# A change to a kernel

A Trainium2 kernel in raw Bass. Each change is traced through the code before it is run; then its result is given, and at the end why.

## The inputs

From the reference program:

~~~python
D_MODEL = 1024
BATCH = 1
SEQ = 256
DEPTH = 2
N_MIXERS = 2
DIFF_HEAD_DIM = 64
DIFF_HEADS = D_MODEL // (2 * DIFF_HEAD_DIM)
MOBA_HEAD_DIM = 64
MOBA_HEADS = D_MODEL // MOBA_HEAD_DIM
MOBA_BLOCK = 256
MOBA_TOPK = 3
Q_BLOCK = 128
MOBA_Q_CHUNK = 16
D_FF = 2816
N_EXPERTS = 8
TOP_K_EXPERTS = 2
D_EXPERT = 3584
NORM_EPS = 1e-6
SUBLN_EPS = 1e-5
N_DIFF_LAYERS = (DEPTH + 1) // 2
N_MOBA_LAYERS = DEPTH // 2
kernel_name = 'hybrid_diffattn_moba_moe_trunk'
_drawn_inputs = setup_inputs
def setup_inputs(seed: int = 0) -> dict:
    key = jax.random.key(seed)
    ks = jax.random.split(key, 18)
    D = D_MODEL
    nrm = jax.random.normal
    return {
        'x': nrm(ks[0], (BATCH, SEQ, D), jnp.float32),
        'norm_mix': 1.0 + 0.02 * nrm(ks[1], (DEPTH, D), jnp.float32),
        'norm_ffn': 1.0 + 0.02 * nrm(ks[2], (DEPTH, D), jnp.float32),
        'diff_w_qkv': nrm(ks[3], (N_DIFF_LAYERS, D, 3 * D), jnp.float32) * D ** -0.5,
        'diff_w_o': nrm(ks[4], (N_DIFF_LAYERS, D, D), jnp.float32) * D ** -0.5,
        'diff_lambda': 0.1 * nrm(ks[5], (N_DIFF_LAYERS, 4, DIFF_HEAD_DIM), jnp.float32),
        'diff_subln': 1.0 + 0.02 * nrm(ks[6], (N_DIFF_LAYERS, 2 * DIFF_HEAD_DIM), jnp.float32),
        'moba_w_qkv': nrm(ks[7], (N_MOBA_LAYERS, D, 3 * D), jnp.float32) * D ** -0.5,
        'moba_w_o': nrm(ks[8], (N_MOBA_LAYERS, D, D), jnp.float32) * D ** -0.5,
        'ffn_w_gate': nrm(ks[9], (N_DIFF_LAYERS, D, D_FF), jnp.float32) * D ** -0.5,
        'ffn_w_up': nrm(ks[10], (N_DIFF_LAYERS, D, D_FF), jnp.float32) * D ** -0.5,
        'ffn_w_down': nrm(ks[11], (N_DIFF_LAYERS, D_FF, D), jnp.float32) * D_FF ** -0.5,
        'moe_router': nrm(ks[12], (N_MOBA_LAYERS, D, N_EXPERTS), jnp.float32) * D ** -0.5,
        'moe_w_gate': nrm(ks[13], (N_MOBA_LAYERS, N_EXPERTS, D, D_EXPERT), jnp.float32) * D ** -0.5,
        'moe_w_up': nrm(ks[14], (N_MOBA_LAYERS, N_EXPERTS, D, D_EXPERT), jnp.float32) * D ** -0.5,
        'moe_w_down': nrm(ks[15], (N_MOBA_LAYERS, N_EXPERTS, D_EXPERT, D), jnp.float32) * D_EXPERT ** -0.5,
        'final_norm': 1.0 + 0.02 * nrm(ks[16], (D,), jnp.float32),
    }
def setup_inputs(seed=0):
    import zlib
    import numpy as np
    out = dict(_drawn_inputs(seed))
    spreads = {}
    factors = {}
    for name, (base, spread) in spreads.items():
        noise = np.random.default_rng([zlib.crc32(name.encode()), seed]).standard_normal(out[name].shape)
        drawn = base * np.exp(spread * noise) if base else spread * noise
        out[name] = __import__('jax').numpy.asarray(drawn.astype(out[name].dtype))
    for name, factor in factors.items():
        out[name] = (out[name] * factor).astype(out[name].dtype)
    return out
~~~

## The kernel

This version passes the check below. Parts that the changes do not touch are left out, as marked.

~~~python
import math
from contextlib import ExitStack
import numpy as np
import concourse.bass as bass
from concourse import mybir
F32 = mybir.dt.float32
F32R = mybir.dt.float32r
I32 = mybir.dt.int32
U32 = mybir.dt.uint32
ALU = mybir.AluOpType
ACT = mybir.ActivationFunctionType
AX = mybir.AxisListType
P = 128
GROUP = 512
RING = 7
HL = 6
AHEAD = 5
GS = 8
# ... lines 19 to 22 left out
def trunk(nc, x, norm_mix, norm_ffn, diff_w_qkv, diff_w_o, diff_lambda, diff_subln, moba_w_qkv, moba_w_o,
          ffn_w_gate, ffn_w_up, ffn_w_down, moe_router, moe_w_gate, moe_w_up, moe_w_down, final_norm, out):
    _, T, D = x.shape
    TB = T // P
    KD = D // P
    FF = ffn_w_gate.shape[2]
    E, DE = moe_w_gate.shape[1], moe_w_gate.shape[3]
    W = 512
# ... lines 31 to 33 left out
    PAIRS = D // P
    UNITS = PAIRS * TB
    EPS, SUB_EPS, SUB = 1e-6, 1e-5, 1.0 - (0.8 - 0.6 * math.exp(0.0))
    LAM_INIT = 0.8 - 0.6 * math.exp(0.0)
# ... lines 38 to 41 left out
    slots = []
    def cols(w, k, c, n):
        return w[0].rearrange("(k p) n -> p k n", p=P)[:, :, c:c + n]
    def rows(w, r, n):
        return w[0][r:r + n, :].rearrange("(g p) n -> p g n", p=P)
# ... lines 47 to 53 stand in the diff
            slots.append((rows(wo, r, W), GS))
        if layer == 0:
# ... lines 56 to 58 left out
            for c in range(NF + 1):
# ... lines 60 to 64 left out
                if c > 0:
                    down_slot[c - 1] = len(slots)
                    slots.append((rows(ffn_w_down, (c - 1) * W, width[c - 1]), width[c - 1] // P * D // GROUP))
# ... lines 68 to 73 stand in the diff
    dve_upto = [n - pool_upto[n] for n in range(NG + 1)]
    item_slots = [("gate", 0), ("up", 0)]
# ... lines 76 to 82 left out
    with ExitStack() as ctx:
        def sb(name, shape, dt=F32, stack=ctx):
            return stack.enter_context(nc.sbuf_tensor(name, shape, dt))
        def sem(name):
            return ctx.enter_context(nc.semaphore(name))
        ring = sb("ring", [P, RING, SLOT])
        whi = sb("whi", [P, HL, GROUP], F32R)
        wlo = sb("wlo", [P, HL, GROUP], F32R)
        xhi = sb("xhi", [P, KD, T], F32R)
        xlo = sb("xlo", [P, KD, T], F32R)
        res = sb("res", [P, TB, D])
        rowbuf = sb("rowbuf", [P, TB, D])
        rt = sb("rt", [P, KD, E])
        expert_no = sb("expert_no", [P, E])
        ident = sb("ident", [P, P])
        ones = sb("ones", [P, P])
        before = sb("before", [P, P])
        slotno = sb("slotno", [P, P])
        gain_rows = sb("gain_rows", [40, P])
        gain_cols = sb("gain_cols", [P, 40])
        small = sb("small", [P, 16])
        ssq = sb("ssq", [P, 5, TB])
        rstd = sb("rstd", [P, 5, TB])
        q_scale = sb("q_scale", [P, 2, PAIRS])
# ... lines 107 to 109 left out
        prob_inv = sb("prob_inv", [P, 2, UNITS, 2])
        mix = sb("mix", [P, UNITS])
        head_ssq = sb("head_ssq", [P, TB, PAIRS])
        head_rstd = sb("head_rstd", [P, TB, PAIRS])
        attn = ExitStack()
        qT = sb("qT", [P, PAIRS, T], F32, attn)
        kT = sb("kT", [P, PAIRS, T], F32, attn)
        val = sb("val", [P, TB, D], F32, attn)
        probs = sb("probs", [P, 2, 2, T], F32, attn)
        lam = probs[:, 0, 0, :].rearrange("p (a d) -> p a d", a=4)
        lam_prod = probs[:, 0, 1, 0:64]
        junk = sb("junk", [P, P], F32, attn)
        probsT = sb("probsT", [P, 2, 4, P], F32, attn)
# ... lines 123 to 125 left out
        gain = hid[:, :, :].rearrange("p b n -> p (b n)")
# ... lines 127 to 156 left out
        extra_f = sb("extra_f", [P, 4])
        extra = sb("extra", [P, 4], I32)
# ... lines 159 to 166 stand in the diff
        hi_done = sem("hi_done")
        lo_dve = sem("lo_dve")
        lo_pool = sem("lo_pool")
        group_used = sem("group_used")
        consts = sem("consts")
        ones_set = sem("ones_set")
        gains_T = sem("gains_T")
        gains_set = sem("gains_set")
        lam_exp = sem("lam_exp")
        lam_dot = sem("lam_dot")
# ... lines 177 to 179 left out
        turn_done = sem("turn_done")
# ... lines 181 to 186 stand in the diff
        mixed = sem("mixed")
        probT_done = sem("probT_done")
        probT_out = sem("probT_out")
        pv_done = sem("pv_done")
        o_done = sem("o_done")
        o_ssq = sem("o_ssq")
# ... lines 193 to 224 left out
        m_hlo = sem("m_hlo")
# ... lines 226 to 231 stand in the diff
            return ring[:, s % RING, g * GROUP:(g + 1) * GROUP]
        def wait_group(eng, n):
            if by_pool[n]:
                eng.wait_ge(lo_pool, pool_upto[n + 1])
            else:
                eng.wait_ge(lo_dve, dve_upto[n + 1])
# ... lines 238 to 246 left out
        def wait_item_group(eng, i, m):
# ... lines 248 to 250 left out
            else:
# ... lines 252 to 262 stand in the diff
                    sp.wait_ge(lo_pool, pool_upto[n])
                dst = ring[:, s % RING, 0:groups * GROUP].rearrange("p (k n) -> p k n", n=src.shape[2])
                sp.dma_start(dst, src).then_inc(slot_full[s % RING], 16)
# ... lines 266 to 275 left out
            def item(e):
                for j, (kind, c) in enumerate(item_slots):
# ... lines 278 to 280 left out
                    else:
                        w = moe_w_gate if kind == "gate" else moe_w_up
                        src = w[0][e, :, c * W:(c + 1) * W].rearrange("(k p) n -> p k n", p=P)
# ... lines 284 to 293 left out
            for tb in range(TB):
                sp.wait_ge(out_rows, tb + 1)
                sp.dma_start(out[0, tb * P:(tb + 1) * P, :], rowbuf[:, tb, :]).then_inc(stored, 16)
# ... lines 297 to 307 stand in the diff
                    s, g = group_of[m]
                    if g == 0:
                        act.wait_ge(slot_full[s % RING], 16 * (s // RING + 1))
                    if m >= HL:
                        act.wait_ge(group_used, m - HL + 1)
                    nc.scalar.copy(whi[:, m % HL, :], ring_group(s, g)).then_inc(hi_done, 1)
                split[0] = max(split[0], min(n, NG))
            def square_sums(norm, arrived):
                for tb in range(TB):
# ... lines 317 to 336 stand in the diff
                keys = (u % TB + 1) * P
                if u >= 2:
# ... lines 339 to 386 stand in the diff
                square_sums(2 * layer + 1, lambda tb: (res_done, 2 * TB * layer + tb + 1))
                if layer == 0:
                    build(2)
                    for c in range(NF):
                        w = width[c]
                        split_to(first_group[gate_slot[c] + 1] + AHEAD)
                        act.wait_ge(group_used, first_group[gate_slot[c] + 1])
                        nc.scalar.activation(hid[:, :, 0:w], psA[:, :, 0:w], ACT.Silu).then_inc(silu_done, 1)
                        last = down_slot[c - 1] if c else up_slot[c]
# ... lines 396 to 450 left out
        def _(pool):
            links = [0]
            def link(ins):
                links[0] += 1
                ins.then_inc(chain_pool, 1)
                pool.wait_ge(chain_pool, links[0])
# ... lines 457 to 476 left out
            def halve_to(n):
                for m in range(halved[0], min(n, NG)):
                    if by_pool[m]:
                        s, g = group_of[m]
                        pool.wait_ge(hi_done, m + 1)
                        nc.gpsimd.tensor_tensor(wlo[:, m % HL, :], ring_group(s, g), f(whi[:, m % HL, :]),
                                                ALU.subtract).then_inc(lo_pool, 1)
                halved[0] = max(halved[0], min(n, NG))
            def root(norm):
                for tb in range(TB):
                    pool.wait_ge(ssq_done, TB * norm + tb + 1)
                    at = rstd[:, norm, tb:tb + 1]
# ... lines 489 to 496 stand in the diff
                nc.gpsimd.tensor_tensor(at, at, halfneg[:, 0:PAIRS], ALU.pow).then_inc(o_rstd, 1)
            halve_to(first_group[first_slot["ffn", 0]] + HL)
# ... lines 499 to 515 left out
        def _(dve):
            links = [0]
            def link(ins):
                links[0] += 1
                ins.then_inc(chain_dve, 1)
                dve.wait_ge(chain_dve, links[0])
            halved = [0]
            def halve_to(n):
                for m in range(halved[0], min(n, NG)):
                    if not by_pool[m]:
                        s, g = group_of[m]
                        dve.wait_ge(hi_done, m + 1)
# ... lines 528 to 557 stand in the diff
                keys = (u % TB + 1) * P
# ... lines 559 to 565 stand in the diff
                ins.then_inc(min_done, 1)
            def combine(u):
                keys = (u % TB + 1) * P
                dve.wait_ge(exp_done, u + 1)
                link(nc.vector.reciprocal(prob_inv[:, 0, u, :], prob_sum[:, 0, u, :]))
                link(nc.vector.tensor_scalar(mix[:, u:u + 1], prob_sum[:, 0, u, 0:1], prob_inv[:, 0, u, 1:2],
                                             small[:, 4:5], ALU.mult, ALU.mult))
# ... lines 573 to 604 stand in the diff
            for layer in range(2):
                for pair in range(PAIRS):
# ... lines 607 to 654 stand in the diff
                for tb, ps in enumerate((psA, psB)):
# ... lines 656 to 662 stand in the diff
                    halve_to(first_group[up_slot[c] + 1] + AHEAD)
                    dve.wait_ge(silu_done, c + 1)
                    dve.wait_ge(group_used, first_group[up_slot[c] + 1])
                    nc.vector.tensor_tensor(hid[:, :, 0:w], psB[:, :, 0:w], hid[:, :, 0:w], ALU.mult).then_inc(hid_done, 1)
                    last = down_slot[c - 1] if c else up_slot[c]
                    halve_to(first_group[last + 1] + AHEAD)
                    for q in range(w // (2 * P)):
                        dve.wait_ge(hhi_done, 2 * c + q + 1)
                        nc.vector.tensor_tensor(
                            hlo[:, 2 * q:2 * q + 2, :].rearrange("p k t -> p (k t)"), psB[:, q, :],
                            f(hhi[:, 2 * q:2 * q + 2, :]).rearrange("p k t -> p (k t)"), ALU.subtract).then_inc(hlo_done, 1)
                end = first_group[first_slot["qkv", 1]]
                halve_to(end + HL)
# ... lines 676 to 689 stand in the diff
            for tb in range(TB):
# ... lines 691 to 693 left out
            nc.vector.tensor_tensor(wtmp[:, 1, :], top[:, :, 1], top[:, :, 0], ALU.subtract).then_inc(wdiff, 1)
# ... lines 695 to 812 left out
            for tb in range(TB):
                dve.wait_ge(rstd_done, TB * 4 + tb + 1)
                nc.vector.scalar_tensor_tensor(out=rowbuf[:, tb, :], in0=res[:, tb, :], scalar=rstd[:, 4, tb:tb + 1],
                                               in1=gain, op0=ALU.mult, op1=ALU.mult).then_inc(out_rows, 1)
        @block.tensor
        def _(pe):
            mm = nc.tensor.matmul
            def three(ps, xh, xl, wh, wl, start, stop, shared=False):
# ... lines 821 to 829 stand in the diff
                        pe.wait_ge(rows_done, ROWS_BEFORE[b] + q // 2 + 1)
                    for tb in range(TB):
# ... lines 832 to 886 stand in the diff
                if layer == 0:
# ... lines 888 to 948 stand in the diff
                for c in range(NF + 1):
# ... lines 950 to 1072 left out
~~~

## The check

Each version is built for the chip and then run in the instruction-level simulator with its race detector on. The run must end, and the outputs must be finite and agree with the reference within bounds. A version can fail by a data race, a semaphore race, a deadlock, NaN or inf, wrong values, a read of memory that it has not written, or a refusal by the build. The simulator fills memory that was never written with NaN and refuses most reads of bytes that still belong to an earlier tile. The race detector takes semaphore waits and drains, with what follows from them, as order. Queue order serves between TensorE's matmuls and transposes, except in the row-tile case below; on another engine it does not order a compute instruction's write after an earlier compute instruction's read, whatever the distance. It also counts as data races, when nothing orders them, two engines on one PSUM bank and 32-partition quadrant, reads included; two matmuls from different row tiles of one tiling mode into one bank and quadrant; and two Pool instructions in which different Q7 cores both read or both write the same 16 partitions, the cores being counted from each operand's start partition. A wait on an engine's compute instruction covers its earlier compute instructions. Most reads of SBUF or PSUM bytes last written under another tensor's name are refused, padding included.

## Change 1, to the kernel above

~~~diff
--- before.py
+++ after.py
@@ -47,7 +47,7 @@
     first_slot = {}
     for layer, (wqkv, wo) in enumerate(((diff_w_qkv, diff_w_o), (moba_w_qkv, moba_w_o))):
         first_slot["qkv", layer] = len(slots)
-        for c in (0, D, W, D + W, 2 * D, 2 * D + W):
+        for c in (0, D, 2 * D, W, D + W, 2 * D + W):
             slots.append((cols(wqkv, KD, c, W), GS))
         first_slot["wo", layer] = len(slots)
         for r in (0, W):
@@ -68,6 +68,15 @@
     NS = len(slots)
     first_group = [sum(g for _, g in slots[:s]) for s in range(NS + 1)]
     NG = first_group[NS]
+    STEPS = UNITS + 2
+    FILL = ([4, 4, 3, 3, 3, 3, 3, 2, 3, 3, 1, 0, 1, 1, 1, 1, 1, 0], [4, 4, 3, 3, 3, 3, 3, 2, 3, 3, 1, 0, 1, 1, 1, 1, 1, 1])
+    HALF_BUILD = 11
+    filled = [[first_group[first_slot["qkv", layer] + 2] + sum(FILL[layer][:t]) for t in range(STEPS + 1)]
+              for layer in range(2)]
+    ends = [[[s for s in range(first_slot["qkv", layer] + 2, first_slot["wo", layer])
+              if filled[layer][t] < first_group[s + 1] <= filled[layer][t + 1]] for t in range(STEPS)]
+            for layer in range(2)]
+    assert all(filled[layer][11] == first_group[first_slot["wo", layer]] for layer in range(2))
     group_of = [(s, g) for s in range(NS) for g in range(slots[s][1])]
     by_pool = [g % POOL_EVERY == POOL_EVERY - 1 for _, g in group_of]
     pool_upto = [sum(by_pool[:n]) for n in range(NG + 1)]
@@ -159,8 +168,9 @@
         psA = ctx.enter_context(nc.psum_tensor("psA", [P, 2, W], F32))
         psB = ctx.enter_context(nc.psum_tensor("psB", [P, 2, W], F32))
         psY = ctx.enter_context(nc.psum_tensor("psY", [P, 4, W], F32))
-        x_in = sem("x_in")
-        small_in = sem("small_in")
+        x_in = [sem(f"x_in{tb}") for tb in range(TB)]
+        gains_in = sem("gains_in")
+        lam_in = sem("lam_in")
         gain_in = sem("gain_in")
         router_in = sem("router_in")
         slot_full = [sem(f"slot_full{r}") for r in range(RING)]
@@ -181,6 +191,7 @@
         xhi_done = sem("xhi_done")
         xlo_done = sem("xlo_done")
         qkv_done = sem("qkv_done")
+        score_half = sem("score_half")
         score_done = sem("score_done")
         min_done = sem("min_done")
         exp_done = sem("exp_done")
@@ -226,6 +237,9 @@
         out_rows = sem("out_rows")
         stored = sem("stored")
         block = ctx.enter_context(nc.Block())
+        def repeat(ap, dim, n):
+            layout = [list(d) for d in ap.ap]
+            return bass.AP(ap.tensor, ap.offset, layout[:dim] + [[0, n]] + layout[dim:])
         def f(ap):
             return ap.bitcast(F32)
         def ring_group(s, g):
@@ -252,11 +266,23 @@
                 eng.wait_ge(lo_dve, i * (IG - IG // POOL_EVERY) + (dve_upto[NG] + m - pool_m + 1))
         BUILDS = [("norm", 0), ("attn", 0), ("norm", 1), ("norm", 2), ("attn", 1), ("norm", 3)]
         ROWS_BEFORE = [0, 2, 4, 6, None, 8]
+        GAIN_ROW = (0, 2 * KD, KD, 3 * KD)
         ROWS_GAINED = 11
+        def turned(b, q):
+            if BUILDS[b][0] == "norm":
+                return psY[:, q, :]
+            return psA[:, q, :] if q < 2 else psY[:, q - 2, :]
         @block.sync
         def _(sp):
-            sp.dma_start(res[:, :, :], x[0].rearrange("(b p) d -> p b d", p=P)).then_inc(x_in, 16)
+            for tb in range(TB):
+                sp.dma_start(res[:, tb, :], x[0, tb * P:(tb + 1) * P, :]).then_inc(x_in[tb], 16)
+            sp.dma_start(gain_rows[0:2 * KD, :], norm_mix.rearrange("l (k p) -> (l k) p", p=P)).then_inc(gains_in, 16)
+            sp.dma_start(gain_rows[2 * KD:4 * KD, :], norm_ffn.rearrange("l (k p) -> (l k) p", p=P)).then_inc(gains_in, 16)
+            sp.dma_start(gain_rows[4 * KD:4 * KD + 1, :], diff_subln[:, :]).then_inc(gains_in, 16)
             for s, (src, groups) in enumerate(slots):
+                if s == 2:
+                    sp.dma_start(lam, diff_lambda[0].partition_broadcast(P)).then_inc(lam_in, 16)
+                    sp.dma_start(rt[:, :, :], moe_router[0].rearrange("(k p) e -> p k e", p=P)).then_inc(router_in, 16)
                 if s >= RING:
                     n = first_group[s - RING + 1]
                     sp.wait_ge(lo_dve, dve_upto[n])
@@ -297,11 +323,6 @@
             sp.wait_ge(stored, 16 * TB)
         @block.scalar
         def _(act):
-            for row, src in ((0, norm_mix[0]), (KD, norm_ffn[0]), (2 * KD, norm_mix[1]), (3 * KD, norm_ffn[1])):
-                act.dma_start(gain_rows[row:row + KD, :], src.rearrange("(k p) -> k p", p=P)).then_inc(small_in, 16)
-            act.dma_start(gain_rows[4 * KD:4 * KD + 1, :], diff_subln[:, :]).then_inc(small_in, 16)
-            act.dma_start(lam, diff_lambda[0].partition_broadcast(P)).then_inc(small_in, 16)
-            act.dma_start(rt[:, :, :], moe_router[0].rearrange("(k p) e -> p k e", p=P)).then_inc(router_in, 16)
             split = [0]
             def split_to(n):
                 for m in range(split[0], min(n, NG)):
@@ -317,20 +338,21 @@
                     act.wait_ge(*arrived(tb))
                     nc.scalar.activation(rowbuf[:, tb, :], res[:, tb, :], ACT.Square,
                                          accum_out=ssq[:, norm, tb:tb + 1]).then_inc(ssq_done, 1)
-            def build(b):
+            def build(b, first=0, last=KD // 2):
                 kind, j = BUILDS[b]
-                for q in range(KD // 2):
+                for q in range(first, last):
+                    bank = turned(b, q)
                     act.wait_ge(turn_done, 4 * b + q + 1)
                     if kind == "norm":
                         for k in range(2 * q, 2 * q + 2):
-                            col = (0, KD, 2 * KD, 3 * KD)[j] + k
-                            ins = nc.scalar.activation(xhi[:, k, :], psY[:, q, (k % 2) * T:(k % 2 + 1) * T], ACT.Copy,
+                            col = GAIN_ROW[j] + k
+                            ins = nc.scalar.activation(xhi[:, k, :], bank[:, (k % 2) * T:(k % 2 + 1) * T], ACT.Copy,
                                                        scale=gain_cols[:, col:col + 1])
                     elif j == 0:
-                        ins = nc.scalar.activation(xhi[:, 2 * q:2 * q + 2, :], psY[:, q, :], ACT.Copy,
+                        ins = nc.scalar.activation(xhi[:, 2 * q:2 * q + 2, :], bank, ACT.Copy,
                                                    scale=gain_cols[:, 4 * KD:4 * KD + 1])
                     else:
-                        ins = nc.scalar.copy(xhi[:, 2 * q:2 * q + 2, :], psY[:, q, :])
+                        ins = nc.scalar.copy(xhi[:, 2 * q:2 * q + 2, :], bank)
                     ins.then_inc(xhi_done, 1)
             def exps(layer, u):
                 n = UNITS * layer + u
@@ -339,48 +361,58 @@
                     act.wait_ge(probT_done, n - 1)
                 act.wait_ge(min_done, n + 1)
                 for i in range(2):
-                    ins = nc.scalar.activation(probs[:, u % 2, i, 0:keys], psY[:, 2 * (u % 2) + i, 0:keys], ACT.Exp,
+                    ins = nc.scalar.activation(probs[:, u % 2, i, 0:keys], psY[:, u % 2, i * T:i * T + keys], ACT.Exp,
                                                scale=-1.0, bias=score_min[:, layer, u, i:i + 1],
                                                accum_out=prob_sum[:, layer, u, i:i + 1])
                 ins.then_inc(exp_done, 1)
-            def copy_probT(u):
-                blocks = u % TB + 1
-                act.wait_ge(probT_done, u + 1)
+            def copy_probT(layer, u):
+                n = UNITS * layer + u
+                blocks = (u % TB + 1) * (1 if layer == 0 else 2)
+                act.wait_ge(probT_done, n + 1)
                 if u >= 2:
-                    act.wait_ge(pv_done, u - 1)
-                nc.scalar.copy(probsT[:, u % 2, 0:blocks, :], psA[:, u % 2, 0:blocks * P]).then_inc(probT_out, 1)
+                    act.wait_ge(pv_done, n - 1)
+                nc.scalar.copy(probsT[:, u % 2, 0:blocks, :], psY[:, 2, 0:blocks * P]).then_inc(probT_out, 1)
+            def copy_out(layer, j):
+                half, kind = divmod(j, 3)
+                act.wait_ge(group_used, first_group[first_slot["qkv", layer] + j + 1])
+                ps = psA if j % 2 == 0 else psB
+                if kind == 0:
+                    for b in range(4):
+                        pair = 4 * half + b
+                        ins = nc.scalar.activation(qT[:, pair, :], ps[:, b // 2, (b % 2) * T:(b % 2 + 1) * T],
+                                                   ACT.Copy, scale=q_scale[:, layer, pair:pair + 1])
+                elif kind == 1:
+                    ins = nc.scalar.copy(kT[:, 4 * half:4 * half + 4, :], ps[:, :, :])
+                else:
+                    ins = nc.scalar.copy(val[:, :, half * W:(half + 1) * W], ps[:, :, :])
+                ins.then_inc(qkv_done, 1)
+            square_sums(0, lambda tb: (x_in[tb], 16))
             split_to(HL)
-            square_sums(0, lambda tb: (x_in, 16))
-            act.wait_ge(lam_dot, 1)
-            nc.scalar.activation(small[:, 2:4], small[:, 0:2], ACT.Exp).then_inc(lam_exp, 1)
             act.wait_ge(gains_set, 1)
             for layer in range(2):
                 if layer == 1:
                     square_sums(2, lambda tb: (res_done, TB + tb + 1))
                 build(3 * layer)
                 s0 = first_slot["qkv", layer]
-                for j in range(6):
+                for j in range(2):
                     split_to(first_group[s0 + j + 1] + AHEAD)
-                    act.wait_ge(group_used, first_group[s0 + j + 1])
-                    ps = psA if j % 2 == 0 else psB
-                    if j in (0, 2):
-                        for b in range(4):
-                            pair = 2 * j + b
-                            ins = nc.scalar.activation(qT[:, pair, :], ps[:, b // 2, (b % 2) * T:(b % 2 + 1) * T],
-                                                       ACT.Copy, scale=q_scale[:, layer, pair:pair + 1])
-                    elif j in (1, 3):
-                        ins = nc.scalar.copy(kT[:, 2 * j - 2:2 * j + 2, :], ps[:, :, :])
-                    else:
-                        ins = nc.scalar.copy(val[:, :, (j - 4) * W:(j - 3) * W], ps[:, :, :])
-                    ins.then_inc(qkv_done, 1)
-                split_to(first_group[first_slot["wo", layer]] + HL)
-                for u in range(UNITS):
-                    exps(layer, u)
-                    if layer == 0 and u >= 1:
-                        copy_probT(u - 1)
+                    copy_out(layer, j)
                 if layer == 0:
-                    copy_probT(UNITS - 1)
-                build(3 * layer + 1)
+                    act.wait_ge(lam_dot, 1)
+                    nc.scalar.activation(small[:, 2:4], small[:, 0:2], ACT.Exp).then_inc(lam_exp, 1)
+                for t in range(STEPS):
+                    if t < UNITS:
+                        exps(layer, t)
+                    split_to(filled[layer][t] + AHEAD + FILL[layer][t] // 2)
+                    if 1 <= t <= UNITS:
+                        copy_probT(layer, t - 1)
+                    split_to(filled[layer][t + 1] + AHEAD)
+                    for s in ends[layer][t]:
+                        copy_out(layer, s - s0)
+                    if t == HALF_BUILD:
+                        build(3 * layer + 1, 0, 2)
+                split_to(first_group[first_slot["wo", layer] + 1] + AHEAD)
+                build(3 * layer + 1, 2, 4)
                 if layer == 1:
                     act.dma_start(gain, norm_ffn[1].partition_broadcast(P)).then_inc(gain_in, 16)
                 split_to(first_group[first_slot["wo", layer] + 2] + HL)
@@ -489,8 +521,11 @@
                     link(nc.gpsimd.tensor_scalar(at, ssq[:, norm, tb:tb + 1], 1.0 / D, EPS, ALU.mult, ALU.add))
                     nc.gpsimd.tensor_tensor(at, at, halfneg[:, 0:1], ALU.pow).then_inc(rstd_done, 1)
             root(0)
-            halve_to(first_group[first_slot["wo", 0]] + HL)
             for half in range(2):
+                if half == 0:
+                    halve_to(filled[0][UNITS // 2 + 2] + AHEAD)
+                else:
+                    halve_to(first_group[first_slot["wo", 0] + 1] + AHEAD)
                 pool.wait_ge(o_ssq, (half + 1) * UNITS // 2)
                 at = head_rstd[:, half, :]
                 link(nc.gpsimd.tensor_scalar(at, head_ssq[:, half, :], 1.0 / P, SUB_EPS, ALU.mult, ALU.add))
@@ -528,30 +563,31 @@
                         nc.vector.tensor_tensor(wlo[:, m % HL, :], ring_group(s, g), f(whi[:, m % HL, :]),
                                                 ALU.subtract).then_inc(lo_dve, 1)
                 halved[0] = max(halved[0], min(n, NG))
-            def norm_rows(norm):
+            def norm_diag(norm):
                 for tb in range(TB):
                     dve.wait_ge(rstd_done, TB * norm + tb + 1)
-                    nc.vector.tensor_scalar(rowbuf[:, tb, :], res[:, tb, :], rstd[:, norm, tb:tb + 1], None,
+                    nc.vector.tensor_scalar(rowbuf[:, tb, 0:P], ident[:, :], rstd[:, norm, tb:tb + 1], None,
                                             ALU.mult).then_inc(rows_done, 1)
-            def build(b):
+            def build(b, first=0, last=KD // 2):
                 kind, j = BUILDS[b]
-                for q in range(KD // 2):
+                for q in range(first, last):
+                    bank = turned(b, q)
                     dve.wait_ge(xhi_done, 4 * b + q + 1)
                     if kind == "norm":
                         for k in range(2 * q, 2 * q + 2):
-                            col = (0, KD, 2 * KD, 3 * KD)[j] + k
+                            col = GAIN_ROW[j] + k
                             ins = nc.vector.scalar_tensor_tensor(
-                                out=xlo[:, k, :], in0=psY[:, q, (k % 2) * T:(k % 2 + 1) * T],
+                                out=xlo[:, k, :], in0=bank[:, (k % 2) * T:(k % 2 + 1) * T],
                                 scalar=gain_cols[:, col:col + 1], in1=f(xhi[:, k, :]), op0=ALU.mult, op1=ALU.subtract)
                     else:
                         hi = f(xhi[:, 2 * q:2 * q + 2, :]).rearrange("p k t -> p (k t)")
                         lo = xlo[:, 2 * q:2 * q + 2, :].rearrange("p k t -> p (k t)")
                         if j == 0:
                             ins = nc.vector.scalar_tensor_tensor(
-                                out=lo, in0=psY[:, q, :], scalar=gain_cols[:, 4 * KD:4 * KD + 1], in1=hi,
+                                out=lo, in0=bank, scalar=gain_cols[:, 4 * KD:4 * KD + 1], in1=hi,
                                 op0=ALU.mult, op1=ALU.subtract)
                         else:
-                            ins = nc.vector.tensor_tensor(lo, psY[:, q, :], hi, ALU.subtract)
+                            ins = nc.vector.tensor_tensor(lo, bank, hi, ALU.subtract)
                     ins.then_inc(xlo_done, 1)
             def minima(layer, u):
                 n = UNITS * layer + u
@@ -559,7 +595,7 @@
                 d = dist[:, 0:P] if u % TB == 0 else dist[:, P:3 * P]
                 dve.wait_ge(score_done, n + 1)
                 for i in range(2):
-                    s = psY[:, 2 * (u % 2) + i, 0:keys]
+                    s = psY[:, u % 2, i * T:i * T + keys]
                     ins = nc.vector.tensor_tensor_reduce(
                         out=s, in0=s, in1=d, scale=slopes[layer][2 * (u // TB) + i], scalar=3e38, op0=ALU.add,
                         op1=ALU.min, accum_out=score_min[:, layer, u, i:i + 1])
@@ -573,32 +609,26 @@
                 nc.vector.scalar_tensor_tensor(
                     out=probs[:, u % 2, 0, 0:keys], in0=probs[:, u % 2, 1, 0:keys], scalar=mix[:, u:u + 1],
                     in1=probs[:, u % 2, 0, 0:keys], op0=ALU.mult, op1=ALU.add).then_inc(mixed, 1)
-            def invert_and_copy(u):
-                blocks = 2 * (u % TB + 1)
+            def invert(u):
                 dve.wait_ge(exp_done, UNITS + u + 1)
                 nc.vector.reciprocal(prob_inv[:, 1, u, :], prob_sum[:, 1, u, :]).then_inc(mixed, 1)
-                dve.wait_ge(probT_done, UNITS + u + 1)
-                if u >= 2:
-                    dve.wait_ge(pv_done, UNITS + u - 1)
-                nc.vector.tensor_copy(probsT[:, u % 2, 0:blocks, :],
-                                      psA[:, u % 2, 0:blocks * P]).then_inc(probT_out, 1)
             def output_rows(layer, u):
                 pair, tb = u // TB, u % TB
                 dve.wait_ge(pv_done, UNITS * layer + u + 1)
                 rows_ = rowbuf[:, tb, pair * P:(pair + 1) * P]
                 if layer == 0:
-                    nc.vector.tensor_scalar(rows_, psB[:, u % 2, 0:P], prob_inv[:, 0, u, 0:1], None,
+                    nc.vector.tensor_scalar(rows_, psY[:, 3, 0:P], prob_inv[:, 0, u, 0:1], None,
                                             ALU.mult).then_inc(o_done, 1)
                     dve.wait_ge(o_done, u + 1)
+                    at = tb * (PAIRS // 2) + pair % (PAIRS // 2)
                     nc.vector.tensor_tensor_reduce(
                         out=junk[:, :], in0=rows_, in1=rows_, scale=1.0, scalar=0.0, op0=ALU.mult, op1=ALU.add,
-                        accum_out=head_ssq[:, u // (UNITS // 2), u % (UNITS // 2):u % (UNITS // 2) + 1]).then_inc(o_ssq, 1)
+                        accum_out=head_ssq[:, pair // (PAIRS // 2), at:at + 1]).then_inc(o_ssq, 1)
                 else:
                     dve.wait_ge(mixed, UNITS + u + 1)
-                    for i in range(2):
-                        ins = nc.vector.tensor_scalar(rows_[:, 64 * i:64 * i + 64], psB[:, u % 2, 64 * i:64 * i + 64],
-                                                      prob_inv[:, 1, u, i:i + 1], None, ALU.mult)
-                    ins.then_inc(o_done, 1)
+                    nc.vector.tensor_tensor(rows_.rearrange("p (i d) -> p i d", i=2),
+                                            psY[:, 3, 0:P].rearrange("p (i d) -> p i d", i=2),
+                                            repeat(prob_inv[:, 1, u, :], 2, 64), ALU.mult).then_inc(o_done, 1)
             def add_to_residual(tb, ps):
                 r = res[:, tb, :]
                 return nc.vector.tensor_tensor(r, ps.rearrange("p b n -> p (b n)"), r, ALU.add)
@@ -607,48 +637,54 @@
                     for i in range(2):
                         nc.vector.memset(q_scale[64 * i:64 * i + 64, layer, pair:pair + 1],
                                          -SCALE / slopes[layer][2 * pair + i])
-            dve.wait_ge(small_in, 16 * 6)
-            for i in range(2):
-                ins = nc.vector.tensor_tensor_reduce(
-                    out=lam_prod, in0=lam[:, 2 * i, :], in1=lam[:, 2 * i + 1, :], scale=1.0, scalar=0.0,
-                    op0=ALU.mult, op1=ALU.add, accum_out=small[:, i:i + 1])
-                if i == 0:
-                    link(ins)
-            ins.then_inc(lam_dot, 1)
             halve_to(HL)
+            dve.wait_ge(consts, 1)
+            norm_diag(0)
             dve.wait_ge(gains_T, 1)
             nc.vector.tensor_copy(gain_cols[:, 0:4 * KD], psA[:, 0, 0:4 * KD])
             nc.vector.tensor_scalar(gain_cols[:, 4 * KD:4 * KD + 1], psA[:, 0, 4 * KD:4 * KD + 1], SUB, None,
                                     ALU.mult).then_inc(gains_set, 1)
-            norm_rows(0)
-            dve.wait_ge(lam_exp, 1)
-            link(nc.vector.tensor_tensor(small[:, 5:6], small[:, 3:4], small[:, 2:3], ALU.subtract))
-            link(nc.vector.tensor_scalar(small[:, 4:5], small[:, 5:6], -LAM_INIT, None, ALU.add))
             for layer in range(2):
                 build(3 * layer)
-                halve_to(first_group[first_slot["wo", layer]] + HL)
+                halve_to(filled[layer][0] + AHEAD)
                 if layer == 0:
-                    dve.wait_ge(consts, 1)
-                for u in range(UNITS + 2):
-                    if u < UNITS:
-                        minima(layer, u)
-                    if 1 <= u <= UNITS:
+                    dve.wait_ge(lam_in, 16)
+                    for i in range(2):
+                        ins = nc.vector.tensor_tensor_reduce(
+                            out=lam_prod, in0=lam[:, 2 * i, :], in1=lam[:, 2 * i + 1, :], scale=1.0, scalar=0.0,
+                            op0=ALU.mult, op1=ALU.add, accum_out=small[:, i:i + 1])
+                        if i == 0:
+                            link(ins)
+                    ins.then_inc(lam_dot, 1)
+                    dve.wait_ge(lam_exp, 1)
+                    link(nc.vector.tensor_tensor(small[:, 5:6], small[:, 3:4], small[:, 2:3], ALU.subtract))
+                    link(nc.vector.tensor_scalar(small[:, 4:5], small[:, 5:6], -LAM_INIT, None, ALU.add))
+                for t in range(STEPS):
+                    if t < UNITS:
+                        minima(layer, t)
+                    if 1 <= t <= UNITS:
                         if layer == 0:
-                            combine(u - 1)
+                            combine(t - 1)
                         else:
-                            invert_and_copy(u - 1)
-                    if u >= 2:
-                        output_rows(layer, u - 2)
-                    if layer == 0 and u in (UNITS // 2 + 1, UNITS + 1):
-                        half = 0 if u < UNITS else 1
+                            invert(t - 1)
+                    halve_to(filled[layer][t] + AHEAD + FILL[layer][t] // 2)
+                    if t >= 2:
+                        output_rows(layer, t - 2)
+                    halve_to(filled[layer][t + 1] + AHEAD)
+                    if layer == 0 and t in (UNITS // 2 + 2, STEPS - 1):
+                        half = 0 if t < UNITS else 1
+                        if half:
+                            halve_to(first_group[first_slot["wo", 0] + 1] + AHEAD)
                         dve.wait_ge(o_rstd, half + 1)
-                        for m in range(half * UNITS // 2, (half + 1) * UNITS // 2):
-                            pair, tb = m // TB, m % TB
-                            rows_ = rowbuf[:, tb, pair * P:(pair + 1) * P]
-                            ins = nc.vector.tensor_scalar(
-                                rows_, rows_, head_rstd[:, half, m % (UNITS // 2):m % (UNITS // 2) + 1], None, ALU.mult)
+                        for tb in range(TB):
+                            rows_ = rowbuf[:, tb, half * W:(half + 1) * W].rearrange("p (h d) -> p h d", d=P)
+                            factor = head_rstd[:, half, tb * (PAIRS // 2):(tb + 1) * (PAIRS // 2)]
+                            ins = nc.vector.tensor_tensor(rows_, rows_, repeat(factor, 2, P), ALU.mult)
                         ins.then_inc(rows_done, 1)
-                build(3 * layer + 1)
+                    if t == HALF_BUILD:
+                        build(3 * layer + 1, 0, 2)
+                halve_to(first_group[first_slot["wo", layer] + 1] + AHEAD)
+                build(3 * layer + 1, 2, 4)
                 end = first_group[first_slot["wo", layer] + 2]
                 halve_to(end + HL)
                 dve.wait_ge(group_used, end)
@@ -656,7 +692,7 @@
                     add_to_residual(tb, ps[:, :, :]).then_inc(res_done, 1)
                 if layer == 1:
                     break
-                norm_rows(1)
+                norm_diag(1)
                 build(2)
                 for c in range(NF):
                     w = width[c]
@@ -676,14 +712,16 @@
                 dve.wait_ge(group_used, end)
                 for tb in range(TB):
                     add_to_residual(tb, psY[:, 2 * tb:2 * tb + 2, :]).then_inc(res_done, 1)
-                norm_rows(2)
+                norm_diag(2)
             dve.wait_ge(rt_split, 1)
             nc.vector.tensor_tensor(rt_lo[:, :, :], rt[:, :, :], f(rt_hi[:, :, :]), ALU.subtract).then_inc(rt_split, 1)
-            norm_rows(3)
+            norm_diag(3)
             build(5)
             dve.wait_ge(gain_in, 16)
+            dve.wait_ge(turn_done, 4 * 6)
             for tb in range(TB):
-                ins = nc.vector.tensor_tensor(rowbuf[:, tb, :], rowbuf[:, tb, :], gain, ALU.mult)
+                ins = nc.vector.scalar_tensor_tensor(out=rowbuf[:, tb, :], in0=res[:, tb, :], scalar=rstd[:, 3, tb:tb + 1],
+                                                     in1=gain, op0=ALU.mult, op1=ALU.mult)
             ins.then_inc(rows_done, 1)
             dve.wait_ge(logit_mm, 1)
             link(nc.vector.tensor_copy(logit[:, :, :], psA[:, 0, 0:TB * E].rearrange("p (b e) -> p b e", e=E)))
@@ -821,9 +859,9 @@
                 mm(ps, xh, wh, start=start, stop=False, skip_group_check=shared)
                 mm(ps, xh, wl, start=False, stop=False, skip_group_check=shared)
                 return mm(ps, xl, wh, start=False, stop=stop, skip_group_check=shared)
-            def build(b):
+            def build(b, first=0, last=KD // 2):
                 kind, j = BUILDS[b]
-                for q in range(KD // 2):
+                for q in range(first, last):
                     if b == 4:
                         pe.wait_ge(o_done, UNITS + (q // 2 + 1) * UNITS // 2)
                     elif kind == "attn":
@@ -832,55 +870,86 @@
                         if kind == "norm" and q == 0:
                             pe.wait_ge(rows_done, ROWS_BEFORE[b] + tb + 1)
                         for k in range(2):
-                            ins = nc.tensor.transpose(psY[:, q, k * T + tb * P:k * T + (tb + 1) * P],
-                                                      rowbuf[:, tb, (2 * q + k) * P:(2 * q + k + 1) * P], ident[:, :])
+                            at = turned(b, q)[:, k * T + tb * P:k * T + (tb + 1) * P]
+                            chunk = slice((2 * q + k) * P, (2 * q + k + 1) * P)
+                            if kind == "norm":
+                                ins = mm(at, res[:, tb, chunk], rowbuf[:, tb, 0:P], start=True, stop=True)
+                            else:
+                                ins = nc.tensor.transpose(at, rowbuf[:, tb, chunk], ident[:, :])
                     ins.then_inc(turn_done, 1)
+            def cols_group(s, g, b, ps, w=W):
+                n, per = first_group[s] + g, GROUP // w
+                wait_group(pe, n)
+                for kk in range(per):
+                    k = per * g + kk
+                    pe.wait_ge(xlo_done, 4 * b + k // 2 + 1)
+                    for tb in range(TB):
+                        xs = slice(tb * P, (tb + 1) * P)
+                        ws = slice(kk * w, (kk + 1) * w)
+                        ins = three(ps[:, tb, 0:w], xhi[:, k, xs], xlo[:, k, xs], whi[:, n % HL, ws],
+                                    wlo[:, n % HL, ws], k == 0, k == KD - 1)
+                ins.then_inc(group_used, 1)
             def cols_slot(s, b, ps, w=W):
-                per = GROUP // w
                 for g in range(slots[s][1]):
-                    n = first_group[s] + g
-                    wait_group(pe, n)
-                    for kk in range(per):
-                        k = per * g + kk
-                        if k % 2 == 0:
-                            pe.wait_ge(xlo_done, 4 * b + k // 2 + 1)
-                        for tb in range(TB):
-                            xs = slice(tb * P, (tb + 1) * P)
-                            ws = slice(kk * w, (kk + 1) * w)
-                            ins = three(ps[:, tb, 0:w], xhi[:, k, xs], xlo[:, k, xs], whi[:, n % HL, ws],
-                                        wlo[:, n % HL, ws], k == 0, k == KD - 1)
-                    ins.then_inc(group_used, 1)
-            def turned_slot(s, b, ps):
-                for k in range(KD):
-                    n = first_group[s] + k
-                    wait_group(pe, n)
-                    pe.wait_ge(xlo_done, 4 * b + k // 2 + 1)
-                    for fb in range(4):
-                        ws = slice(fb * P, (fb + 1) * P)
-                        ins = three(ps[:, fb // 2, (fb % 2) * T:(fb % 2 + 1) * T], whi[:, n % HL, ws],
-                                    wlo[:, n % HL, ws], xhi[:, k, :], xlo[:, k, :],
-                                    k == 0 and fb % 2 == 0, k == KD - 1, shared=True)
-                    ins.then_inc(group_used, 1)
+                    cols_group(s, g, b, ps, w)
+            def turned_group(s, k, b, ps):
+                n = first_group[s] + k
+                wait_group(pe, n)
+                pe.wait_ge(xlo_done, 4 * b + k // 2 + 1)
+                for fb in range(4):
+                    ws = slice(fb * P, (fb + 1) * P)
+                    ins = three(ps[:, fb // 2, (fb % 2) * T:(fb % 2 + 1) * T], whi[:, n % HL, ws],
+                                wlo[:, n % HL, ws], xhi[:, k, :], xlo[:, k, :],
+                                k == 0 and fb % 2 == 0, k == KD - 1, shared=True)
+                ins.then_inc(group_used, 1)
+            def qkv_group(layer, j, g):
+                if g == 0:
+                    if j >= 2:
+                        pe.wait_ge(qkv_done, 6 * layer + j - 1)
+                    elif layer == 0:
+                        pe.wait_ge(gains_set, 1)
+                (cols_group if j % 3 == 2 else turned_group)(first_slot["qkv", layer] + j, g, 3 * layer,
+                                                             psA if j % 2 == 0 else psB)
+            def rows_group(s, g, left, outs, first, last):
+                n, (k, half) = first_group[s] + g, divmod(g, 2)
+                wait_group(pe, n)
+                xh, xl = left(k)
+                for tb in range(TB):
+                    xs = slice(tb * P, (tb + 1) * P)
+                    ins = three(outs[tb][:, half, :], xh[:, xs], xl[:, xs], whi[:, n % HL, :],
+                                wlo[:, n % HL, :], first and k == 0, last and g >= slots[s][1] - 2)
+                ins.then_inc(group_used, 1)
             def rows_slot(s, left, outs, first, last):
                 for g in range(slots[s][1]):
-                    n, (k, half) = first_group[s] + g, divmod(g, 2)
-                    wait_group(pe, n)
-                    xh, xl = left(k)
-                    for tb in range(TB):
-                        xs = slice(tb * P, (tb + 1) * P)
-                        ins = three(outs[tb][:, half, :], xh[:, xs], xl[:, xs], whi[:, n % HL, :],
-                                    wlo[:, n % HL, :], first and k == 0, last and g >= slots[s][1] - 2)
-                    ins.then_inc(group_used, 1)
+                    rows_group(s, g, left, outs, first, last)
+            def wo_group(layer, j, g):
+                def attn_left(k):
+                    if j == 0 and g == 0:
+                        pe.wait_ge(xlo_done, 4 * (3 * layer + 1) + 2)
+                    elif j == 1:
+                        pe.wait_ge(xlo_done, 4 * (3 * layer + 1) + 2 + k // 2 + 1)
+                    return xhi[:, 4 * j + k, :], xlo[:, 4 * j + k, :]
+                rows_group(first_slot["wo", layer] + j, g, attn_left, (psA, psB), j == 0, j == 1)
+            def fill(layer, first, last):
+                for n in range(first, last):
+                    s, g = group_of[n]
+                    if s < first_slot["wo", layer]:
+                        qkv_group(layer, s - first_slot["qkv", layer], g)
+                    else:
+                        wo_group(layer, s - first_slot["wo", layer], g)
             def scores(layer, u):
                 n, pair, tb = UNITS * layer + u, u // TB, u % TB
                 keys = (tb + 1) * P
-                pe.wait_ge(qkv_done, 6 * layer + (2 if pair < 4 else 4))
+                pe.wait_ge(qkv_done, 6 * layer + (2 if pair < PAIRS // 2 else 5))
                 if u >= 2:
                     pe.wait_ge(exp_done, n - 1)
                 for i in range(2):
                     rows_ = slice(64 * i, 64 * i + 64)
-                    ins = mm(psY[:, 2 * (u % 2) + i, 0:keys], qT[rows_, pair, tb * P:(tb + 1) * P],
+                    ins = mm(psY[:, u % 2, i * T:i * T + keys], qT[rows_, pair, tb * P:(tb + 1) * P],
                              kT[rows_, pair, 0:keys], start=True, stop=True)
+                    if i == 0:
+                        ins.then_inc(score_half, 1)
+                        pe.wait_ge(score_half, n + 1)
                 ins.then_inc(score_done, 1)
             def turn_probs(layer, u):
                 n, tb = UNITS * layer + u, u % TB
@@ -888,61 +957,55 @@
                     pe.wait_ge(mixed, u + 1)
                 else:
                     pe.wait_ge(exp_done, n + 1)
-                if u >= 2:
-                    pe.wait_ge(probT_out, n - 1)
-                else:
-                    pe.wait_ge(qkv_done, 6 * layer + 5)
+                if u >= 1:
+                    pe.wait_ge(probT_out, n)
                 at = 0
                 for i in range(1 if layer == 0 else 2):
                     for kb in range(tb + 1):
-                        ins = nc.tensor.transpose(psA[:, u % 2, at * P:(at + 1) * P],
+                        ins = nc.tensor.transpose(psY[:, 2, at * P:(at + 1) * P],
                                                   probs[:, u % 2, i, kb * P:(kb + 1) * P], ident[:, :])
                         at += 1
                 ins.then_inc(probT_done, 1)
             def weigh_values(layer, u):
                 n, pair, tb = UNITS * layer + u, u // TB, u % TB
                 pe.wait_ge(probT_out, n + 1)
-                if u >= 2:
-                    pe.wait_ge(o_done, n - 1)
-                else:
-                    pe.wait_ge(qkv_done, 6 * layer + 6)
+                pe.wait_ge(qkv_done, 6 * layer + (3 if pair < PAIRS // 2 else 6))
+                if u >= 1:
+                    pe.wait_ge(o_done, n)
                 heads = 1 if layer == 0 else 2
                 wide = P // heads
                 for i in range(heads):
                     for kb in range(tb + 1):
                         c = pair * P + i * wide
-                        ins = mm(psB[:, u % 2, i * wide:(i + 1) * wide], probsT[:, u % 2, i * (tb + 1) + kb, :],
+                        ins = mm(psY[:, 3, i * wide:(i + 1) * wide], probsT[:, u % 2, i * (tb + 1) + kb, :],
                                  val[:, kb, c:c + wide], start=kb == 0, stop=kb == tb)
                 ins.then_inc(pv_done, 1)
             pe.wait_ge(consts, 1)
-            pe.wait_ge(small_in, 16 * 6)
+            pe.wait_ge(gains_in, 16 * 3)
             nc.tensor.transpose(psA[:, 0, 0:4 * KD + 1], gain_rows[0:4 * KD + 1, :],
                                 ident[0:4 * KD + 1, 0:4 * KD + 1]).then_inc(gains_T, 1)
             for layer in range(2):
                 b = 3 * layer
                 build(b)
-                s0 = first_slot["qkv", layer]
-                for j in range(6):
-                    if j >= 2:
-                        pe.wait_ge(qkv_done, 6 * layer + j - 1)
-                    elif layer == 0:
-                        pe.wait_ge(gains_set, 1)
-                    (turned_slot if j < 4 else cols_slot)(s0 + j, b, psA if j % 2 == 0 else psB)
-                for u in range(UNITS + 2):
-                    if u < UNITS:
-                        scores(layer, u)
-                    if 1 <= u <= UNITS:
-                        turn_probs(layer, u - 1)
-                    if u >= 2:
-                        weigh_values(layer, u - 2)
-                build(b + 1)
-                pe.wait_ge(o_done, UNITS * (layer + 1))
                 for j in range(2):
-                    def attn_left(g, j=j):
-                        k = 4 * j + g
-                        pe.wait_ge(xlo_done, 4 * (b + 1) + k // 2 + 1)
-                        return xhi[:, k, :], xlo[:, k, :]
-                    rows_slot(first_slot["wo", layer] + j, attn_left, (psA, psB), j == 0, j == 1)
+                    for g in range(GS):
+                        qkv_group(layer, j, g)
+                for t in range(STEPS):
+                    start, stop = filled[layer][t], filled[layer][t + 1]
+                    middle = start + FILL[layer][t] // 2
+                    if t < UNITS:
+                        scores(layer, t)
+                    fill(layer, start, middle)
+                    if 1 <= t <= UNITS:
+                        turn_probs(layer, t - 1)
+                    fill(layer, middle, stop)
+                    if t >= 2:
+                        weigh_values(layer, t - 2)
+                    if t == HALF_BUILD:
+                        build(b + 1, 0, 2)
+                fill(layer, filled[layer][STEPS], first_group[first_slot["wo", layer] + 1])
+                build(b + 1, 2, 4)
+                fill(layer, first_group[first_slot["wo", layer] + 1], first_group[first_slot["wo", layer] + 2])
                 if layer == 1:
                     break
                 build(2)
~~~

### Trace

1. Hunks in order.
- The qkv slot order becomes q0, k0, v0, q1, k1, v1. `STEPS`, `FILL`, `filled`, `ends` and `HALF_BUILD` are new.
- `x_in` becomes one semaphore per tb. `small_in` becomes `gains_in` and `lam_in`. `score_half` and `repeat` are new.
- `GAIN_ROW` and `turned` are new. The input DMAs move to the sync queue.
- ACT: `build` takes a range, scores move to psY banks 0/1, probT to bank 2, and `copy_out` is spread over the steps.
- Pool: halving is split around `o_ssq`.
- DVE: `norm_diag` writes a diagonal, the lambda work moves, PV is read from psY bank 3, and rows are scaled with stride-0 operands. The final gained rows are computed from `res`.
- PE: norm turns become matmuls of `res` with the diagonal. Groups are interleaved with attention.

2. Gains. `norm_mix` as (l k) fills rows 0..15 and `norm_ffn` fills rows 16..31. `GAIN_ROW` = (0, 16, 8, 24) serves mix0, ffn0, mix1, ffn1, which is the order of j in `BUILDS`. Subln stays in row 32. Three DMAs give 48, and PE waits `16 * 3`. Only the full count is awaited, so sharing one semaphore is sound.

3. Norm build. PE computes `mm(at, res[:, tb, chunk], rowbuf[:, tb, 0:P])`. Since lhsT.T @ diag gives res[t,d]*rstd[t] at [d,t], this is the turned normalised row. Does PE know that `res` has landed? x_in[tb] goes to ACT Square, then ssq_done, Pool rstd_done, DVE rows_done, and PE waits `ROWS_BEFORE[b] + tb + 1` for both tb at q=0. Square also writes `rowbuf`, but before the diagonal, through the same chain. `ident` is covered by DVE's `consts` wait, which now precedes `norm_diag(0)`. Each target region is a complete start/stop group, so a later start in the bank clears only bits.

4. rows_done counts: diag0 gives 1,2; attention halves 3,4; diag1 5,6; diag2 7,8; diag3 9,10; gained 11. `ROWS_BEFORE` [0,2,4,6,None,8] and `ROWS_GAINED` 11 agree. The gained rowbuf write overwrites the diagonal after `turn_done` 24, and rstd 3 was awaited in norm_diag(3).

5. FILL arithmetic. The first eleven entries sum to 4+4+15+2+3+3+1 = 32, which is four slots of 8, so the assert holds. In layer 0 filled = 16,20,24,27,30,33,36,39,41,44,47,48,48,49,50,51,52,53,53. Slot ends: j=2 (24) at t=1, j=3 (32) at t=4, j=4 (40) at t=7, j=5 (48) at t=10.

6. Are q, k and v ready? weigh(0) at t=2 wants qkv_done 3, and ACT copies j=2 at t=1. scores(8) at t=8 wants 5, and j=4 is copied at t=7. weigh(8) at t=10 wants 6. ACT copies j=5 at t=10 after copy_probT(9), which needs turn_probs(9), and PE issues that before weigh(8). Group reuse: j=3 waits 2, j=4 waits 3, j=5 waits 4, each with the previous tenant of its psA or psB copied.

7. Row tiles. scores puts i=0 (partitions 0..63) and i=1 (64..127) into one psY bank, the hazard the Trainium skill's PSUM page names for different row tiles. `ins.then_inc(score_half, 1)` then `pe.wait_ge(score_half, n + 1)` separates them, and n runs 0..31 over both layers. At u >= 2 the bank waits exp_done n-1, that is exps(u-2), which followed min_done, which followed both scores. The second start clears bits only, and the first result is complete.

8. psY bank 2. turn_probs(u) waits probT_out n, the copy of u-1. The layer-1 maximum is 4*128 = 512 columns, one bank. probsT[u%2] is rewritten after pv_done n-1, that is weigh(u-2). Bank 3: weigh(u) waits o_done n, and output_rows increments it on the instruction that reads the bank. At u=0 of either layer, the earlier readers are build readers, already covered by PE's xlo_done waits. ACT on bank 2 and DVE on bank 3 never share a bank.

9. Half build at t=11. Its targets are psA banks 0,1. The last psA reader is copy_out j=4, covered by qkv_done 5 in scores(8). xhi chunks 0..3 are overwritten after turn_done, and PE had issued all 48 groups before those transposes. Layer 0 needs rows_done 3: DVE scales half 0 at t=10, after output_rows(7) at t=9 gave o_ssq 8. Layer 1 waits o_done 24, met by unit 7. At t=12 wo group 0 waits xlo_done 4*b+2 before its start in psA. psB is free by qkv_done 6. The second half uses psY 0,1 after turn_probs(15), whose mixed/exp wait covers the exp reads. wo j=1 waits +3 and +4 for chunks 4..7.

10. Deadlock through halving. At step t ACT first splits m up to middle+4, needing group_used middle-1. PE needs only scores(t) and fill to middle, and DVE had already halved to filled[t]+5. At t=0: ACT split to 23 needs 17 used, and PE fills to 18. Middle trip t=10: split to 52 needs 46, already filled. The last `halve_to` (61) needs m=60, so group_used 55. PE fills 53..55 after t=17 with no wait on rows_done 4, and DVE had halved to 58. ACT splits to 61 before its build. Pool then reaches o_ssq 16 and gives o_rstd 2. Pool's first target 52 is met before DVE waits o_rstd 1 at t=10. No cycle appears.

11. Lambda. `lam` aliases probs[:,0,0]. ACT waits lam_dot before exps(0), so DVE's reads precede the overwrite. DVE's preceding halve to 21 is fed by ACT's j=1 split. lam_exp follows with nothing circular.

12. Operands and indices. `repeat(prob_inv[:, 1, u, :], 2, 64)` is [P,2,64] with stride 0, against one PSUM input. `repeat(factor, 2, P)` is [P,4,128] against `(h d)` rows. head_ssq index [pair//4, tb*4+pair%4] matches factor's slice. In-place scaling follows o_rstd, which covers the o_ssq reads of those rows.

13. Unseen: Pool lines 499 to 515, and any omitted user of `small_in` or `gain_cols`. Nothing printed contradicts them.

14. Forecast: no fault is found. The riskiest new access is the pair of row-tiled score matmuls in one bank, closed by `pe.wait_ge(score_half, n + 1)`. Next is the psA half build, closed by qkv_done 5 and the xlo_done wait in `wo_group`. The version is expected to pass.

Verdict before the run: it passes the check (chance of passing: 84 in 100).

### Result

The version passed the check.

## Why change 1 passed

A near version failed with a data race:

~~~text
PsumBankConflict: PSUM bank conflict (core 0): PE WRITE(psY) and the earlier PE WRITE(psY) both use PSUM bank 4, partitions 0-31, and nothing orders them: the earlier instruction is PE instruction #210 and engine PE is only synchronized with PE instructions through #209. PSUM collision: two Tensor Engine matmuls from different row tiles (stationary operands at SBUF partitions 0 and 64, tiling mode 64x128) write the same PSUM bank quadrant (partitions 0-127 and 0-127) without ordering. The PE array runs different row tiles of one tiling mode concurrently; on trn2 this is NRT error 1004 (PSUM_COLLISION) at 4 or more fp32 columns per matmul and silently wrong sums at 1-2 columns.
[cut]
~~~

From that version to this one:

~~~diff
--- before.py
+++ after.py
@@ -192,4 +192,5 @@
         xlo_done = sem("xlo_done")
         qkv_done = sem("qkv_done")
+        score_half = sem("score_half")
         score_done = sem("score_done")
         min_done = sem("min_done")
@@ -947,4 +948,7 @@
                     ins = mm(psY[:, u % 2, i * T:i * T + keys], qT[rows_, pair, tb * P:(tb + 1) * P],
                              kT[rows_, pair, 0:keys], start=True, stop=True)
+                    if i == 0:
+                        ins.then_inc(score_half, 1)
+                        pe.wait_ge(score_half, n + 1)
                 ins.then_inc(score_done, 1)
             def turn_probs(layer, u):
~~~

The easiest place to break was `scores`. The kernel before the change gave each half-head its own bank, `psY[:, 2 * (u % 2) + i, 0:keys]`. Now both halves use `psY[:, u % 2, i * T:i * T + keys]`, one bank, with stationary operands at partitions 0 and 64. They are two row tiles of one mode.

The rule comes from the stated check, the message and the Trainium skill's PSUM page: queue order does not serialise different row tiles of one tiling mode into one bank and quadrant. Disjoint columns do not help.

This version puts `ins.then_inc(score_half, 1)` on the first matmul and `pe.wait_ge(score_half, n + 1)` before the second. Only `scores` increments the semaphore, once per unit, so with n from 0 to 31 the wait covers exactly that unit's first half.

The near version lacks only the semaphore and these lines. Its message names two PE writes to psY in PSUM bank 4, operands at 0 and 64, mode 64x128, with PE synchronised only through #209 while the earlier write is #210. With psA and psB taking two banks each, bank 4 is likely `psY[:, 0]`, and so an even unit; the message prints no unit.

On a chip. No chip run of this version is shown, and a pass in the simulator leaves that open.

The trace in hindsight. The forecast was right, and step 7 decided it: it named the shared bank, the two row tiles and the wait, which is the exact fault of the near version. The first eleven `FILL` entries sum to 32, slots end at t = 1, 4, 7 and 10, `rows_done` reaches 11, and the last `halve_to` of 61 needs `group_used` 55, which the fill of 53..55 supplies. The pass settles the doubts on deadlock, half build, lambda aliasing and stride-0 operands for the simulator only. Step 13 left Pool lines 499 to 515 and other omitted users open; the pass shows no fault there in the simulator.

To carry over. When a change moves two matmuls of one tiling mode whose stationary operands start at different row-tile partitions from separate PSUM banks into one bank and quadrant, check for a semaphore wait that covers the first one's completion, or an explicit drain, between them, even though both are on the TensorE queue and write disjoint columns.
